# A change to a kernel

A Trainium2 kernel in Tile. Each change is traced through the code before it is run; then its result is given, and at the end why.

## The inputs

From the reference program:

~~~python
D_MODEL = 2048
BATCH = 1
SEQ = 256
DEPTH = 1
D_MIX = D_MODEL
D_SSD = D_MIX // 2
SSD_HEAD_DIM = 64
SSD_HEADS = D_SSD // SSD_HEAD_DIM
SSD_GROUPS = 2
SSD_HEADS_PER_GROUP = SSD_HEADS // SSD_GROUPS
SSD_STATE = 128
SSD_CONV = 5
SSD_CHUNK = 128
SSD_CONV_DIM = D_SSD + 2 * SSD_GROUPS * SSD_STATE
D_POOL = D_MIX - D_SSD
POOL_WINDOWS = (2, 4, 8, 16)
POOL_GROUPS = len(POOL_WINDOWS)
POOL_GROUP_DIM = D_POOL // POOL_GROUPS
D_IN_PROJ = D_SSD + SSD_CONV_DIM + 2 * SSD_HEADS + D_POOL
D_FF = 5632
FFN_CONV = 3
D_PLE = 256
EPS = 1e-6
F32 = jnp.float32
DEPTH_2 = 2
N_MIXERS = 2
N_FOX_LAYERS = (DEPTH_2 + 1) // 2
N_RET_LAYERS = DEPTH_2 // 2
FOX_HEAD_DIM = 128
FOX_HEADS = D_MODEL // FOX_HEAD_DIM
FOX_WIDTH = FOX_HEADS * FOX_HEAD_DIM
FOX_BLOCK = 128
FOX_IN_COLS = 4 * FOX_WIDTH + FOX_HEADS
RET_QK_DIM = 256
RET_HEADS = D_MODEL // RET_QK_DIM
RET_V_DIM = 2 * RET_QK_DIM
RET_QK_WIDTH = RET_HEADS * RET_QK_DIM
RET_V_WIDTH = RET_HEADS * RET_V_DIM
RET_CHUNK = 128
def setup_inputs(seed=0):
    out = dict(first_inputs(seed))
    for name, value in second_inputs(seed + 1).items():
        if name != "x":
            out[name + "_2"] = value
    return out
def setup_inputs(seed=0):
    import zlib
    import numpy as np
    out = dict(_drawn_inputs(seed))
    spreads = {}
    factors = {'mix_norm_pre': 2.675,
     'mix_norm_post': 3.727,
     'ssd_conv_b': 3.243,
     'ssd_norm': 5.015,
     'ffn_norm_pre': 3.505,
     'ffn_norm_post': 4.981,
     'ffn_conv_b': 5.13,
     'ple_norm_pre': 8.0,
     'ple_norm_post': 5.334,
     'fox_q_gain_2': 8.0,
     'fox_k_gain_2': 8.0,
     'ssd_d': 4.978}
    for name, (base, spread) in spreads.items():
        noise = np.random.default_rng([zlib.crc32(name.encode()), seed]).standard_normal(out[name].shape)
        drawn = base * np.exp(spread * noise) if base else spread * noise
        out[name] = __import__('jax').numpy.asarray(drawn.astype(out[name].dtype))
    for name, factor in factors.items():
        out[name] = (out[name] * factor).astype(out[name].dtype)
    return out
~~~

## The kernel

This version passes the check below. Parts that the changes do not touch are left out, as marked.

~~~python
from collections import deque
from contextlib import ExitStack
import numpy as np
import concourse.bass as bass
import concourse.tile as tile
from concourse import mybir
from concourse._compat import with_exitstack
F32 = mybir.dt.float32
F32R = mybir.dt.float32r
AF = mybir.ActivationFunctionType
ALU = mybir.AluOpType
AX = mybir.AxisListType
P = 128
S = 256
D = 2048
NSLOT = 25
NTEMP = 8
NTINY = 14
MAXPAIR = 7
SCHED = [
    ("D0", 0), ("B0", 4), ("A0", 8), ("X0", 8), ("S0", 10), ("S1", 11), ("T0", 11), ("Y0", 12), ("Y1", 12),
    ("S2", 13), ("X1", 13), ("S3", 14), ("Y2", 14), ("S4", 14), ("Y3", 15), ("T1", 15), ("S5", 16), ("S6", 17),
# ... lines 23 to 26 left out
OUT_ORDER = ((2, 0), (3, 0), (2, 1), (3, 1), (0, 0), (0, 1), (1, 0), (1, 1), (2, 2), (3, 2), (0, 2), (1, 2))
LIVE = [
# ... lines 29 to 41 left out
DFF = 5632
ALPHA = 4.0 ** 0.25
def constants():
# ... lines 45 to 69 left out
    decay = np.transpose(dec, (1, 0, 2)).reshape(P, 8 * S).astype(np.float32)
    return {"c_base": c0.astype(np.float32), "c_ssd": c1, "c_rope": rope, "c_decay": decay}
class Stream:
    def __init__(self, k, order):
        self.k, self.order = k, order
        self.raw, self.pair = {}, {}
        self.nload = self.nsplit = self.ndone = 0
        self.live = []
        for n, v in LIVE:
            self.live += [v] * n
        self.live += [LIVE[-1][1]] * (len(order) + 16 - len(self.live))
    def _load(self):
        i = self.nload
        key, parts, kt, n = self.order[i]
        r = self.k.slot([P, kt, n], F32, "raw")
        for dst, src in parts:
            self.k.nc.sync.dma_start(dst(r), src)
        self.raw[i] = r
        self.nload += 1
    def _split(self):
        i = self.nsplit
        if i not in self.raw:
            self._load()
        key, parts, kt, n = self.order[i]
        r = self.raw.pop(i)
        if kt == 16:
            w = self.k.slot([P, kt, 64], F32R, "few")
            if n < 32:
                self.k.nc.vector.tensor_scalar(w[:, :, n : 32], r, 0.0, None, op0=ALU.mult)
            self.k.nc.scalar.activation(w[:, :, :n], r, AF.Copy)
            self.k.nc.vector.tensor_sub(w[:, :, 32 : 32 + n], r, w[:, :, :n].bitcast(F32))
            self.pair[i] = (w, None)
            self.nsplit += 1
            return
        hi = self.k.slot([P, kt, n], F32R, "hi")
        lo = self.k.slot([P, kt, n], F32R, "lo")
        self.k.nc.scalar.activation(hi, r, AF.Copy)
        self.k.nc.vector.tensor_sub(lo, r, hi.bitcast(F32))
        self.pair[i] = (hi, lo)
        self.nsplit += 1
    def fits(self, pairs, raws):
        d = self.ndone
        for t in range(d, d + max(pairs, 1) + 1):
            if self.live[t] + 2 * max(d + pairs - t, 0) + raws + (0 if t < d + pairs else 2) > NSLOT:
                return False
        return True
    def split_fine(self):
        key, parts, kt, n = self.order[0]
        r = self.raw.pop(0)
        hi = self.k.slot([P, kt, n], F32R, "hi")
        lo = self.k.slot([P, kt, n], F32R, "lo")
        self.pair[0] = (hi, lo)
        self.nsplit += 1
        for q in range(kt):
            self.k.nc.scalar.activation(hi[:, q], r[:, q], AF.Copy)
            self.k.nc.vector.tensor_sub(lo[:, q], r[:, q], hi[:, q].bitcast(F32))
            yield
    def pump(self, most=99):
        n = len(self.order)
        while True:
            pairs, raws = self.nsplit - self.ndone, self.nload - self.nsplit
            if self.nload < n and raws < 3 and self.fits(pairs, raws + 1):
                self._load()
            elif most and self.nsplit < n and raws and pairs < MAXPAIR and self.fits(pairs + 1, raws):
                self._split()
                most -= 1
            elif self.nload < n and raws < 4 and self.fits(pairs, raws + 1):
                self._load()
            else:
                return
    def get(self, key, ahead=0, most=2):
        i = self.ndone + ahead
        assert self.order[i][0] == key, (self.order[i][0], key)
        while self.nsplit <= i:
            self._split()
        self.pump(most)
        return self.pair[i]
    def done(self):
        del self.pair[self.ndone]
        self.ndone += 1
class Kern:
    def __init__(self, ctx, tc, a, out):
        self.tc, self.nc, self.a, self.out = tc, tc.nc, a, out
        self.ctx = ctx
        self.pool = ctx.enter_context(tc.tile_pool(name="sb", bufs=1))
        self.psp = ctx.enter_context(tc.tile_pool(name="ps", bufs=8, space=bass.MemoryType.PSUM))
        self.n = 0
        self.fill = deque()
        self.left = 0
        self.later = []
    def nm(self, s):
        self.n += 1
        return f"{s}_{self.n}"
    def slot(self, shape, dt, name):
        return self.pool.tile(shape, dt, name=self.nm(name), tag="slot", bufs=NSLOT)
    def temp(self, shape, name="t", dt=F32):
        return self.pool.tile(shape, dt, name=self.nm(name), tag="temp", bufs=NTEMP)
    def tiny(self, shape, name="q"):
        return self.pool.tile(shape, F32, name=self.nm(name), tag="tiny", bufs=NTINY)
    def keep(self, shape, name, dt=F32):
        return self.pool.tile(shape, dt, name=name, tag=name)
    def ps(self, shape, name="ps"):
        return self.psp.tile(shape, F32, name=self.nm(name), tag="ps")
    def mm(self, o, l, r, start, stop):
        self.nc.tensor.matmul(o, l, r, start=start, stop=stop, skip_group_check=True)
    def tr(self, o, i):
        k = i.shape[0]
        self.nc.tensor.transpose(o, i, self.ident[:k, :k])
    def act(self, o, i, f, **kw):
        self.nc.scalar.activation(o, i, f, **kw)
    def stt(self, o, x, s, y, op0, op1):
        self.nc.vector.scalar_tensor_tensor(o, x, s, y, op0=op0, op1=op1)
    def rstd(self, o, ssum, scale, eps):
        self.act(o, ssum, AF.Sqrt, scale=scale, bias=eps)
        self.nc.vector.reciprocal(o, o)
    def softplus(self, v, n):
        nc = self.nc
        w, u, s, q, r = (self.tiny([P, n], "sp") for _ in range(5))
        self.stt(w, v, -1.0, v, ALU.mult, ALU.max)
        self.act(u, w, AF.Exp, scale=-1.0)
        nc.vector.tensor_scalar(w, u, 2.0, None, op0=ALU.add)
        nc.vector.reciprocal(w, w)
        nc.vector.tensor_mul(s, u, w)
        nc.vector.tensor_mul(q, s, s)
        nc.vector.tensor_scalar(w, q, 1.0 / 19.0, None, op0=ALU.mult)
        for d in (17, 15, 13, 11, 9, 7, 5, 3):
            self.stt(w, w, 1.0 / d, q, ALU.add, ALU.mult)
        self.stt(w, w, 1.0, s, ALU.add, ALU.mult)
        nc.vector.tensor_scalar(r, v, 0.0, None, op0=ALU.max)
        self.stt(r, w, 2.0, r, ALU.mult, ALU.add)
        return r
    def fillers(self, fs, pieces):
        self.fill.extend(fs)
        self.left = pieces
    def defer(self, ticks, f):
        self.later.append([ticks, f])
    def tick(self):
        now = [f for n, f in self.later if n <= 1]
        self.later = [[n - 1, f] for n, f in self.later if n > 1]
        for f in now:
            f()
        if self.fill:
            n = -(-len(self.fill) // max(self.left, 1))
            for _ in range(n):
                self.fill.popleft()()
            self.left -= 1
    def drain(self):
        while self.fill:
            self.fill.popleft()()
    def part_a(self, ps, toks, hi, lo, xs, n, first, last, mid=None):
        kt = len(xs)
        for t in toks:
            o = ps[t][:, :n]
            c = slice(t * P, (t + 1) * P)
            for q in range(kt):
                self.mm(o, xs[q][0][:, c], hi[:, q, :n], first and q == 0, False)
                self.mm(o, xs[q][0][:, c], lo[:, q, :n], False, False)
            if mid:
                mid()
            for q in range(kt):
                self.mm(o, xs[q][1][:, c], hi[:, q, :n], False, last and q == kt - 1)
    def unit_a(self, keys, x, evac, n=512, phased=0, between=None, mid=None):
        W = self.W
        ps = [self.ps([P, 512], "pa") for _ in range(2)]
        m = len(keys)
        np_ = m - phased
        for i in range(np_):
            hi, lo = W.get(keys[i], most=0 if between and not phased and i == 0 else 2)
            self.part_a(ps, (0,), hi, lo, x(i), n, i == 0, i == m - 1)
            if between and not phased and i == 0:
                between()
            self.part_a(ps, (1,), hi, lo, x(i), n, i == 0, i == m - 1)
            W.done()
            if i < m - 1:
                self.tick()
        if phased:
            for j in range(phased):
                i = np_ + j
                hi, lo = W.get(keys[i], ahead=j)
                self.part_a(ps, (0,), hi, lo, x(i), n, i == 0, i == m - 1)
                if j == 0:
                    self.tick()
            evac(0, ps[0])
            if between:
                between()
            for j in range(phased):
                i = np_ + j
                hi, lo = W.pair[W.ndone]
                self.part_a(ps, (1,), hi, lo, x(i), n, i == 0, i == m - 1, mid if j == phased - 1 else None)
                W.done()
                if j < phased - 1:
                    W.pump()
            evac(1, ps[1])
            W.pump(1)
        else:
            W.pump(1)
            evac(0, ps[0])
            self.tick()
            self.defer(1, lambda: evac(1, ps[1]))
            W.pump(1)
            return
        self.tick()
    def unit_b(self, keys, x, evac, nt=4):
        W = self.W
        ps = [self.ps([P, 2, S], "pb") for _ in range((nt + 1) // 2)]
        m = len(keys)
        for i in range(m):
            hi, lo = W.get(keys[i])
            xs = x(i)
            for q in range(len(xs)):
                xh, xl = xs[q]
                for j in range(nt):
                    o = ps[j // 2][:, j % 2]
                    c = slice(j * P, (j + 1) * P)
                    f = i == 0 and q == 0
                    e = i == m - 1 and q == len(xs) - 1
                    self.mm(o, hi[:, q, c], xh, f and j % 2 == 0, False)
                    self.mm(o, hi[:, q, c], xl, False, False)
                    self.mm(o, lo[:, q, c], xh, False, e)
            W.done()
            if i < m - 1:
                self.tick()
        W.pump(1)
        evac(0, ps[0])
        self.tick()
        self.defer(1, lambda: evac(1, ps[1]))
        W.pump(1)
    def rows_b(self, key, x, m):
        W = self.W
        p = self.ps([P, 512], "pr")
        w, _ = W.get(key)
        for q in range(16):
            xh, xl = x(q // 4)[q % 4]
            self.mm(p[: 32 + m, :S], w[:, q, : 32 + m], xh, q == 0, False)
            self.mm(p[: 32 + m, :S], w[:, q, : 32 + m], xl, False, q == 15)
        W.done()
        W.pump()
        t = self.temp([P, S], "rows")
        self.act(t[: 32 + m], p[: 32 + m, :S], AF.Copy)
        return t
    def new_t(self, name):
        return [None] * 4
    def xk(self, xt):
        return lambda i: [(xt[i][:, 0, q], xt[i][:, 1, q]) for q in range(4)]
    def to_t(self, src, xt, t, step=None):
        for i in range(4):
            if step and i:
                next(step)
            p = self.ps([P, 4, P], "tp")
            for q in range(4):
                self.tr(p[:, q], src[:, (4 * i + q) * P : (4 * i + q + 1) * P])
            if xt[i] is None:
                xt[i] = self.slot([P, 2, 4, S], F32R, "xt")
            o = xt[i][:, :, :, t * P : (t + 1) * P]
            self.act(o[:, 0], p, AF.Copy)
            self.nc.vector.tensor_sub(o[:, 1], p, o[:, 0].bitcast(F32))
    def row(self, ap):
        r = self.slot([P, D], F32, "row")
        self.nc.sync.dma_start(r, ap.to_broadcast([P, D]))
        return r
    def evac_rms(self, y, ssq, g, u, t, p):
        c = slice(u * 512, (u + 1) * 512)
        j = self.temp([P, 512], "junk")
        self.act(j, p, AF.Square, accum_out=ssq[:, t, u : u + 1])
        self.nc.vector.tensor_mul(y[t][:, c], p, g[:, c])
    def rms_add(self, h, y, ssq, t):
        r = self.tiny([P, 1], "r")
        self.nc.vector.tensor_reduce(r, ssq[:, t], axis=AX.X, op=ALU.add)
        self.rstd(r, r, 1.0 / D, self.eps6)
        s2 = self.tiny([P, 2], "s2")
        for q in range(2):
            c = slice(q * 1024, (q + 1) * 1024)
            self.stt(h[t][:, c], y[t][:, c], r, h[t][:, c], ALU.mult, ALU.add)
            self.act(y[t][:, c], h[t][:, c], AF.Square, accum_out=s2[:, q : q + 1])
        return s2
    def rms_apply(self, y, h, s2, g, t):
        r = self.tiny([P, 1], "r")
        self.nc.vector.tensor_reduce(r, s2, axis=AX.X, op=ALU.add)
        self.rstd(r, r, 1.0 / D, self.eps6)
        for q in range(2):
            c = slice(q * 1024, (q + 1) * 1024)
            self.stt(y[t][:, c], h[t][:, c], r, g[:, c], ALU.mult, ALU.mult)
    def evac_ln(self, h, bn, u, t, p):
        c = slice(u * 512, (u + 1) * 512)
        self.stt(h[t][:, c], h[t][:, c], ALPHA, p, ALU.mult, ALU.add)
        self.nc.vector.bn_stats(bn[:, t, u], h[t][:, c])
    def ln_apply(self, h, bn, g, b, t, done=None):
        mv = self.tiny([P, 2], "mv")
        self.nc.vector.bn_aggr(mv, bn[:, t])
        r = self.tiny([P, 1], "r")
        self.rstd(r, mv[:, 1:2], 1.0, self.eps5)
        n = 512 if done and t else 1024
        for q in range(0, D, n):
            c = slice(q, q + n)
            self.stt(h[t][:, c], h[t][:, c], mv[:, 0:1], g[:, c], ALU.subtract, ALU.mult)
            self.stt(h[t][:, c], h[t][:, c], r, b[:, c], ALU.mult, ALU.add)
            if done:
                done(t, c)
    def plan(self):
        a = self.a
        order = []
        def mat(name, w, r0, c0, n=512):
            src = w[r0 : r0 + 512, c0 : c0 + n].rearrange("(k p) n -> p k n", p=P)
            order.append(((name, r0, c0), [(lambda r: r, src)], 4, n))
        def full(name, w, c0, rows=range(0, 2048, 512)):
            for r0 in rows:
                mat(name, w, r0, c0)
        w = a["w_in"][0]
        full("w_in", w, 2592)
        full("w_in", w, 2048)
        order.append(("dt", [(lambda r: r, w[:, 2560:2592].rearrange("(k p) n -> p k n", p=P))], 16, 32))
        for c0 in (1024, 1536, 3104, 0):
            full("w_in", w, c0)
        order.append(("pool", [(lambda r: r, a["pool_w"][0].rearrange("g (k p) n -> p (g k) n", p=P))], 8, 256))
        full("w_in", w, 512)
        w = a["w_out"][0]
        for i, u in OUT_ORDER:
            full("w_out", w, 512 * u, (512 * i,))
        full("w_out", w, 1536)
        w = a["w_ffn_up"][0]
        for u in range(11):
            full("up", w, DFF + 512 * u)
            full("up", w, 512 * u)
        w = a["w_ffn_down"][0]
        for u in range(4):
            full("down", w, 512 * u, range(0, DFF, 512))
        for u in range(4):
            src = a["w_ple"][0][:, 512 * u : 512 * u + 512].rearrange("(k p) n -> p k n", p=P)
            order.append((("ple", u), [(lambda r: r, src)], 2, 512))
            full("gate", a["w_ple_gate"][0], 512 * u)
        w = a["fox_w_in_2"][0]
        full("fox", w, 4096)
        order.append(("f", [(lambda r: r, w[:, 8192:8208].rearrange("(k p) n -> p k n", p=P))], 16, 16))
        for g in range(4):
            if g:
                full("fox", w, 4096 + 512 * g)
            full("fox", w, 512 * g)
            full("fox", w, 2048 + 512 * g)
        for g in range(4):
            full("fox", w, 6144 + 512 * g)
        for u in range(4):
            full("fox_out", a["fox_w_out_2"][0], 512 * u)
        w = a["ret_w_in_2"][0]
        def qk(h):
            for r0 in range(0, 2048, 512):
                order.append(
                    (
                        ("qk", r0, h),
                        [
                            (lambda r: r[:, :, 0:256], w[r0 : r0 + 512, 256 * h : 256 * h + 256].rearrange("(k p) n -> p k n", p=P)),
                            (lambda r: r[:, :, 256:512], w[r0 : r0 + 512, 2048 + 256 * h : 2304 + 256 * h].rearrange("(k p) n -> p k n", p=P)),
                        ],
                        4,
                        512,
                    )
                )
        full("ret", w, 4096)
        qk(0)
        for h in range(1, 8):
            full("ret", w, 4096 + 512 * h)
            qk(h)
            full("ret", w, 8192 + 512 * (h - 1))
        full("ret", w, 8192 + 512 * 7)
        for u in range(4):
            full("ret_out", a["ret_w_out_2"][0], 512 * u, range(0, 4096, 512))
        return order
    def keys(self, name, c0, rows=range(0, 2048, 512)):
        return [(name, r0, c0) for r0 in rows]
    def setup(self):
        nc, a = self.nc, self.a
        base = self.keep([P, 272], "base")
        nc.sync.dma_start(base, a["c_base"])
        self.base = base
        self.ident, self.mask = base[:, 0:128], base[:, 128:256]
        self.sel = self.keep([P, 16], "sel", F32R)
        eps = self.keep([P, 2], "eps")
        nc.gpsimd.memset(eps[:, 0:1], 1e-6)
        nc.gpsimd.memset(eps[:, 1:2], 1e-5)
        self.eps6, self.eps5 = eps[:, 0:1], eps[:, 1:2]
        self.act(self.tiny([P, 1], "warm"), self.eps6, AF.Sqrt)
    def vectors(self):
        nc, a, base = self.nc, self.a, self.base
        self.dtb = self.keep([P, 32], "dtb")
        nc.sync.dma_start(self.dtb, a["ssd_dt_bias"].rearrange("o d h -> o (d h)").to_broadcast([P, 32]))
        self.alog = self.keep([P, 32], "alog")
        nc.sync.dma_start(self.alog, a["ssd_a_log"].rearrange("o d h -> o (d h)").to_broadcast([P, 32]))
        self.bf = self.keep([P, 16], "bf")
        nc.sync.dma_start(self.bf, a["fox_b_f_2"].to_broadcast([P, 16]))
        col = self.keep([P, 274], "col")
        self.cols = col
        r = [self.temp([P, P], "vec") for _ in range(4)]
        def vec(d, ap):
            nc.sync.dma_start(d, ap)
        vec(r[0][0:60], a["ssd_conv_w"][0].rearrange("j (i p) -> (j i) p", p=P))
        vec(r[0][60:72], a["ssd_conv_b"].rearrange("o (i p) -> (o i) p", p=P))
        vec(r[0][72:80], a["pool_scale"].rearrange("o (i p) -> (o i) p", p=P))
        vec(r[0][80:88], a["ssd_norm"].rearrange("o (i p) -> (o i) p", p=P))
        dd = self.tiny([P, 2], "dd")
        vec(dd[0:8], a["ssd_d"].rearrange("o (i e) -> (o i) e", e=2))
        vec(r[1][0:88], a["ffn_conv_w"][0, 0:2].rearrange("j (i p) -> (j i) p", p=P))
        vec(r[2][0:44], a["ffn_conv_w"][0, 2:3].rearrange("j (i p) -> (j i) p", p=P))
        vec(r[2][44:88], a["ffn_conv_b"].rearrange("o (i p) -> (o i) p", p=P))
        vec(r[2][88:89], a["fox_q_gain_2"])
        vec(r[2][89:90], a["fox_k_gain_2"])
        def place():
            self.act(self.sel, base[:, 256:272], AF.Copy)
            self.act(r[3][0:8].rearrange("i (e q) -> i e q", e=2), dd[0:8].unsqueeze(2).to_broadcast([8, 2, 64]), AF.Copy)
            p = self.ps([P, 512], "cols")
            self.tr(p[:, 0:88], r[0][:88])
            self.tr(p[:, 88:96], r[3][:8])
            self.tr(p[:, 96:184], r[1][:88])
            self.tr(p[:, 184:274], r[2][:90])
            self.act(col, p[:, :274], AF.Copy)
        self.place = place
        self.cw = lambda j, i: col[:, 12 * j + i : 12 * j + i + 1]
        self.cb = lambda i: col[:, 60 + i : 61 + i]
        self.pscale = lambda i: col[:, 72 + i : 73 + i]
        self.snorm = lambda i: col[:, 80 + i : 81 + i]
        self.dskip = lambda i: col[:, 88 + i : 89 + i]
        self.fw = lambda j, i: col[:, 96 + 44 * j + i : 97 + 44 * j + i]
        self.fb = lambda i: col[:, 228 + i : 229 + i]
        self.qg, self.kg = col[:, 272:273], col[:, 273:274]
    def run(self):
        nc, a = self.nc, self.a
        self.W = Stream(self, self.plan())
        h = [self.slot([P, D], F32, "h") for _ in range(2)]
        gr = self.slot([P, D], F32, "g1")
        nc.sync.dma_start(gr[0:1], a["mix_norm_pre"])
        for t in range(2):
            for q in range(2):
                c = slice(q * 1024, (q + 1) * 1024)
                nc.sync.dma_start(h[t][:, c], a["x"][0, t * P : (t + 1) * P, c])
            if t == 0:
                self.setup()
        one = self.temp([P, P], "one")
        nc.vector.memset(one[0:1], 1.0)
        self.W.pump(0)
        self.vectors()
        gp = [self.ps([P, 512], "g") for _ in range(4)]
        for q in range(4):
            self.mm(gp[q], one[0:1], gr[0:1, 512 * q : 512 * q + 512], True, True)
        xt = self.new_t("xt")
        y = [self.slot([P, D], F32, "y") for _ in range(2)]
        def chain(t):
            s2 = self.tiny([P, 2], "s2")
            for q in range(2):
                c = slice(q * 1024, (q + 1) * 1024)
                self.act(y[t][:, c], h[t][:, c], AF.Square, accum_out=s2[:, q : q + 1])
            r = self.tiny([P, 1], "r")
            nc.vector.tensor_reduce(r, s2, axis=AX.X, op=ALU.add)
            self.rstd(r, r, 1.0 / D, self.eps6)
            for q in range(4):
                c = slice(q * 512, (q + 1) * 512)
                self.stt(y[t][:, c], h[t][:, c], r, gp[q], ALU.mult, ALU.mult)
# ... lines 524 to 533 left out
    def conv5(self, dst, p, i0):
        for j in range(2):
            self.act(dst[:, j], p[:, j], AF.Identity, scale=self.cw(2, i0 + j), bias=self.cb(i0 + j))
        for j in range(2):
            i = i0 + j
            o, s = dst[:, j], p[:, j]
            for k in (0, 1, 3, 4):
                d = k - 2
                lo, hi = max(0, -d), S - max(0, d)
                self.stt(o[:, lo:hi], s[:, lo + d : hi + d], self.cw(k, i), o[:, lo:hi], ALU.mult, ALU.add)
        self.act(dst, dst, AF.Silu)
    def mixer(self, xt, second):
# ... lines 546 to 549 left out
        TL, TG, SG, SL = (cst[:, 128 * i : 128 * i + 128] for i in range(4))
        ones = cst[:, 512:640]
        mx = [None, None]
        def f_u(b, p, u):
# ... lines 554 to 571 left out
            ic = cst[:, 640 + 256 * g : 896 + 256 * g]
            nc.vector.tensor_mul(v, v, ic.unsqueeze(1).to_broadcast([P, 2, S]))
            nc.vector.tensor_sub(v, v, up[:, :, 8:264])
            hi, lo = mx[u][:, 0, 2 * b : 2 * b + 2], mx[u][:, 1, 2 * b : 2 * b + 2]
# ... lines 576 to 578 left out
        def ev_u(t, p):
            ut[t] = self.temp([P, 512], "ut")
            self.act(ut[t], p, AF.Copy)
        def f_ut():
            for b in range(2):
                p = self.ps([P, 2, S], "uT")
                for j in range(2):
                    for t in range(2):
                        self.tr(p[:, j, t * P : (t + 1) * P], ut[t][:, (2 * b + j) * P : (2 * b + j + 1) * P])
                f_u(b, p, 0)
        self.unit_a(self.keys("w_in", 2592), x, ev_u, between=second)
        self.defer(1, self.place)
        self.defer(2, f_ut)
        sm = self.slot([P, 2048], F32, "sm")
        bc = sm[:, 0:1024].rearrange("p (i t) -> p i t", i=4)
# ... lines 594 to 603 left out
        def f_dt():
# ... lines 605 to 608 left out
            v3, p3 = v.rearrange("p (c h) -> p c h", c=2), p[:, 0:128].rearrange("p (c h) -> p c h", c=2)
            nc.vector.tensor_add(v3, p3[:, :, 0:32], self.dtb.unsqueeze(1).to_broadcast([P, 2, 32]))
            nc.vector.tensor_add(v3, p3[:, :, 32:64], v3)
            dt = self.softplus(v, 64)
# ... lines 613 to 615 left out
            self.stt(da.rearrange("p (c h) -> p c h", c=2), dt.rearrange("p (c h) -> p c h", c=2), -1.0,
                     ea.unsqueeze(1).to_broadcast([P, 2, 32]), ALU.mult, ALU.mult)
            st["dt"], st["da"] = dt, da
            nc.vector.tensor_scalar(rr, cst[:, 0:512], 0.0, None, op0=ALU.mult)
            self.act(selp.rearrange("p i (e q) -> p i e q", e=2),
                     self.sel.bitcast(F32).rearrange("p (i e) -> p i e", e=2).unsqueeze(3).to_broadcast([P, 8, 2, 64]), AF.Copy)
        def f_cb():
            p = self.ps([P, 4, P], "cb")
            for g in range(2):
                for c in range(2):
                    self.mm(p[:, 2 * g + c], bc[:, g, c * P : (c + 1) * P], bc[:, 2 + g, c * P : (c + 1) * P], g == 0 and c == 0, True)
            for g in range(2):
                for c in range(2):
                    nc.vector.tensor_mul(cbm[g].rearrange("p (c d l) -> p c d l", c=2, d=2)[:, c],
                                         p[:, 2 * g + c].unsqueeze(1).to_broadcast([P, 2, P]),
                                         cst[:, 0:256].rearrange("p (d l) -> p d l", d=2))
        def f_btok():
            p = self.ps([P, 4, P], "bt")
            for g in range(2):
                for d in range(2):
                    self.tr(p[:, 2 * g + d], bc[:, g, d * P : (d + 1) * P])
            self.act(btok, p.rearrange("p a b -> p (a b)"), AF.Copy)
# ... lines 638 to 661 left out
        def f_xdt(g):
# ... lines 663 to 665 left out
            for c in range(2):
                p = self.ps([P, 4, P], "xt")
                for i in range(4):
                    self.tr(p[:, i], xs[:, 4 * g + i, c * P : (c + 1) * P])
                for d in range(2):
                    s = dt[:, 32 * c + 16 * d + 8 * g : 32 * c + 16 * d + 8 * g + 8]
                    nc.vector.tensor_mul(xd[:, 2 * c + d].rearrange("p (h q) -> p h q", h=8),
                                         p.rearrange("p a (e q) -> p (a e) q", e=2),
                                         s.unsqueeze(2).to_broadcast([P, 8, 64]))
            dx = [self.temp([P, 512], "dx") for _ in range(2)]
            for d, k in ((0, 0), (1, 3)):
                s = dte[:, 16 * d + 8 * g : 16 * d + 8 * g + 8]
                nc.vector.tensor_mul(dx[d].rearrange("p (h q) -> p h q", h=8),
                                     xd[:, k].rearrange("p (h q) -> p h q", h=8),
                                     s.unsqueeze(2).to_broadcast([P, 8, 64]))
            st["dx"] = dx
        def f_state(g):
            for d, o in ((0, stf), (1, stb)):
                p = self.ps([P, 512], "st")
                self.mm(p, btok[:, 256 * g + 128 * d : 256 * g + 128 * d + 128], st["dx"][d], True, True)
                self.act(o, p, AF.Copy)
        def f_seg(i):
            ac = st["ac"]
            m = []
            for h in (2 * i, 2 * i + 1):
                p = self.ps([P, 512], "seg")
                self.mm(p, self.sel[:112, h : h + 1].to_broadcast([112, P]), rr[:112], True, True)
                e = self.temp([P, 512], "e")
                for c in range(2):
                    for d in range(2):
# ... lines 696 to 702 left out
            self.mm(p[:, :S], selp[:112, i], rr[:112, 128:384], True, True)
            eo = self.temp([P, S], "eo")
            self.act(eo, p[:, :S], AF.Exp)
            st["m", i], st["eo", i] = m, eo
        def f_y(i):
# ... lines 708 to 711 left out
            for e in range(2):
                o = p[64 * e : 64 * e + 64]
                for c in range(2):
                    for d in range(2):
                        self.mm(o[:, c * P : (c + 1) * P], xd[:, 2 * c + d, 128 * j + 64 * e : 128 * j + 64 * e + 64],
                                m[e][:, (2 * c + d) * P : (2 * c + d + 1) * P], c == 0 and d == 0, d == 1)
            self.mm(p[:, 256:384], stb[:, 128 * j : 128 * j + 128], bc[:, 2 + g, 0:128], False, True)
            self.mm(p[:, 384:512], stf[:, 128 * j : 128 * j + 128], bc[:, 2 + g, 128:256], False, True)
            nc.vector.tensor_mul(eo, p[:, 256:512], eo)
            nc.vector.tensor_add(eo, p[:, 0:256], eo)
            v = xs[:, i]
            self.stt(v, v, self.dskip(i), eo, ALU.mult, ALU.add)
        def f_gate(i):
            v = xs[:, i]
            nc.vector.tensor_mul(v, v, zt[i // 4][:, i % 4])
            sq = self.temp([P, S], "sq")
            self.act(sq, v, AF.Square)
            st["sq", i] = sq
        def f_ssq(i):
            g, j = i // 4, i % 4
            if j == 0:
                st["ssq", g] = self.ps([P, 512], "ssq")
            self.mm(st["ssq", g][:, :S], ones, st.pop(("sq", i)), j == 0, j == 3)
        def f_norm(g):
            rs = self.temp([P, S], "rs")
            self.rstd(rs, st["ssq", g][:, :S], 1.0 / 512.0, self.eps6)
            nc.vector.tensor_mul(xs[:, 4 * g : 4 * g + 4], xs[:, 4 * g : 4 * g + 4], rs.unsqueeze(1).to_broadcast([P, 4, S]))
            yt[g] = self.slot([P, 2, 4, S], F32R, "yt")
            for j in range(4):
                i = 4 * g + j
                hi, lo = yt[g][:, 0, j], yt[g][:, 1, j]
                self.act(hi, xs[:, i], AF.Copy, scale=self.snorm(i))
                self.stt(lo, xs[:, i], self.snorm(i), hi.bitcast(F32), ALU.mult, ALU.subtract)
        zt = [None, None]
        def f_z(b, p, u):
            if b == 0:
                zt[u] = self.slot([P, 4, S], F32, "zt")
            self.act(zt[u][:, 2 * b : 2 * b + 2], p, AF.Silu)
        def f_pool(g):
            whi, wlo = st["pool"]
            p = self.ps([P, 2, S], "pool")
            for o in range(2):
                for k in range(2):
                    xh, xl = mx[g // 2][:, 0, 2 * (g % 2) + k], mx[g // 2][:, 1, 2 * (g % 2) + k]
                    c = slice(o * P, (o + 1) * P)
                    self.mm(p[:, o], whi[:, 2 * g + k, c], xh, o == 0 and k == 0, False)
                    self.mm(p[:, o], whi[:, 2 * g + k, c], xl, False, False)
                    self.mm(p[:, o], wlo[:, 2 * g + k, c], xh, False, k == 1)
            if g % 2 == 0:
                yt[2 + g // 2] = self.slot([P, 2, 4, S], F32R, "yt")
# ... lines 762 to 766 left out
        steps = {"D": lambda i: f_dt(), "B": lambda i: (f_cb(), f_btok()), "A": lambda i: f_acum(), "X": f_xdt, "S": f_seg,
                 "T": f_state, "Y": f_y, "G": f_gate, "Q": f_ssq, "N": f_norm}
        def ticks(a, n):
            return [lambda t=t: [steps[k[0]](int(k[1:])) for k, v in SCHED if v == t] for t in range(a, a + n)]
        xs = self.slot([P, 8, S], F32, "xs")
        def unit_x(u):
            self.unit_b(self.keys("w_in", 1024 + 512 * u), x,
                        lambda b, p: self.conv5(xs[:, 4 * u + 2 * b : 4 * u + 2 * b + 2], p, 4 * u + 2 * b))
        self.fillers(ticks(0, 4), 4)
        unit_x(0)
# ... lines 777 to 791 left out
        ps = {}
# ... lines 793 to 814 left out
        def end(t, p):
            self.evac_rms(y, ssq, g, 3, t, p)
            s2 = self.rms_add(h, y, ssq, t)
            self.rms_apply(y, h, s2, g2, t)
        self.xt = xt = self.new_t("xt")
        self.unit_a(self.keys("w_out", 1536), yk, end, phased=4, mid=lambda: self.to_t(y[0], xt, 0))
        self.y = y
    def ffn(self):
        nc, a, W = self.nc, self.a, self.W
        h, y, xt = self.h, self.y, self.xt
        x = self.xk(xt)
        hs = []
        for u in range(11):
            val = [None, None]
            if u == 0:
                vt = [None, None]
                def ev(t, p):
                    vt[t] = self.temp([P, 512], "vt")
                    self.act(vt[t], p, AF.Copy)
                def vtr():
                    for b in range(2):
                        val[b] = self.ps([P, 2, S], "val")
                    for t in range(2):
                        for j in range(4):
                            self.tr(val[j // 2][:, j % 2, t * P : (t + 1) * P], vt[t][:, j * P : (j + 1) * P])
                self.unit_a(self.keys("up", DFF), x, ev, phased=4, between=lambda: self.to_t(y[1], xt, 1))
                del y
                self.y = None
                self.defer(1, vtr)
            else:
                def ev(b, p, val=val):
                    val[b] = p
# ... lines 847 to 849 left out
            def eg(b, p, u=u, hu=hu, val=val):
                t = self.temp([P, 2, S], "g")
                for j in range(2):
                    i = 4 * u + 2 * b + j
# ... lines 854 to 865 left out
        self.xt = None
# ... lines 867 to 874 left out
        def end(t, p):
            self.evac_rms(y, ssq, g, 3, t, p)
            s2 = self.rms_add(h, y, ssq, t)
            self.rms_apply(y, h, s2, g2, t)
        pt = self.temp([P, 2, S], "p")
        nc.sync.dma_start(pt, a["p"][0, 0].rearrange("(t p) c -> p t c", p=P))
        self.pp = pp = self.slot([P, 2, 2, S], F32R, "pT")
        def f_p():
            p = self.ps([P, 2, S], "pT")
            for k in range(2):
                for t in range(2):
                    self.tr(p[:, k, t * P : (t + 1) * P], pt[:, t, k * P : (k + 1) * P])
            self.act(pp[:, 0], p, AF.Copy)
            nc.vector.tensor_sub(pp[:, 1], p, pp[:, 0].bitcast(F32))
        self.defer(2, f_p)
        self.xt = xt = self.new_t("xt")
        self.unit_a(self.keys("down", 1536, rows), hk, end, phased=4, mid=lambda: self.to_t(y[0], xt, 0))
        self.y = y
    def ple(self):
        nc, a, W = self.nc, self.a, self.W
        h, y = self.h, self.y
        xt, pp = self.xt, self.pp
# ... lines 897 to 901 left out
        self.xt = xt2 = self.new_t("xt")
        def first():
            self.to_t(y[1], xt, 1)
        for u in range(4):
# ... lines 906 to 909 left out
            def ev(t, p, u=u, pl=pl):
                if not gp:
                    gp.append(self.row(a["ple_norm_post"]))
                c = slice(u * 512, (u + 1) * 512)
                s = self.temp([P, 512], "sig")
                self.act(s, p, AF.Sigmoid)
                nc.vector.tensor_mul(yn[t][:, c], s, pl[t])
# ... lines 917 to 929 left out
    def fox(self):
        nc, a, W = self.nc, self.a, self.W
        h = self.h
        xt = self.xt
        x = self.xk(xt)
        vo, qt, kt, yt = {}, {}, {}, {}
        cr = self.slot([P, 512], F32R, "crow")
        tri = self.temp([P, 256], "tri")
        nc.sync.dma_start(tri[:, 0:128], a["c_ssd"][:, 0:128])
        nc.sync.dma_start(tri[:, 128:256], a["c_ssd"][:, 512:640])
        fr = {}
        def ev_v(g):
            def ev(t, p):
                if t == 0:
                    vo[g] = self.slot([P, 2, 2, 512], F32, "vo")
                self.act(vo[g][:, 0, t], p, AF.Copy)
            return ev
        def ev_qk(d, g, gain, scale):
            st = {}
            def ev(t, p):
                if t == 0:
                    d[g] = self.slot([P, 2, 4, S], F32R, "qk")
                sq = self.tiny([P, 4], "sq")
                j = self.temp([P, 512], "junk")
                for e in range(4):
                    c = slice(e * P, (e + 1) * P)
# ... lines 956 to 959 left out
                nc.vector.tensor_mul(j.rearrange("p (e q) -> p e q", e=4), p.rearrange("p (e q) -> p e q", e=4),
                                     sq.unsqueeze(2).to_broadcast([P, 4, P]))
                st[t] = j
                if t == 1:
                    self.defer(3, tp)
            def tp():
                for t in range(2):
                    pt = self.ps([P, 4, P], "qT")
                    for e in range(4):
                        self.tr(pt[:, e], st[t][:, e * P : (e + 1) * P])
                    hi, lo = d[g][:, 0, :, t * P : (t + 1) * P], d[g][:, 1, :, t * P : (t + 1) * P]
                    self.act(hi, pt, AF.Copy, scale=gain)
                    self.stt(lo, pt, gain, hi.bitcast(F32), ALU.mult, ALU.subtract)
                st.clear()
            return ev
        def f_lf():
            p = self.ps([P, 512], "fT")
            for t in range(2):
                self.tr(p[:, 48 * t : 48 * t + 48], fr["f"][:48, t * P : (t + 1) * P])
            v = self.tiny([P, 32], "v")
            v3, p3 = v.rearrange("p (c h) -> p c h", c=2), p[:, 0:96].rearrange("p (c h) -> p c h", c=2)
            nc.vector.tensor_add(v3, p3[:, :, 0:16], self.bf.unsqueeze(1).to_broadcast([P, 2, 16]))
            self.stt(v3, p3[:, :, 32:48], -1.0, v3, ALU.mult, ALU.subtract)
            lf = self.softplus(v, 32)
            nc.vector.tensor_scalar(lf, lf, -1.0, None, op0=ALU.mult)
            fr["lf"] = lf
# ... lines 986 to 1002 left out
        def f_s(n):
# ... lines 1004 to 1007 left out
            for t in range(2):
# ... lines 1009 to 1012 left out
                self.mm(o, q[:, 1, e, qs], k[:, 0, e], False, False)
                self.mm(o, so.to_broadcast([48, P]), cr[:48, 256:512], False, True)
            w = self.temp([P, 2, S], "w")
            mx = self.tiny([P, 2], "mx")
            nc.vector.tensor_tensor_reduce(w[:, 0, 0:P], p[:, 0, 0:P], self.mask, op0=ALU.add, op1=ALU.max, scale=1.0,
# ... lines 1018 to 1031 left out
        def f_pt(n):
            w = fr.pop(("w", n))
            p = self.ps([P, 512], "pT")
            self.tr(p[:, 0:128], w[:, 0, 0:P])
            self.tr(p[:, 128:256], w[:, 1, 0:P])
            self.tr(p[:, 256:384], w[:, 1, P:S])
            t = self.temp([P, 384], "pt")
            self.act(t, p[:, 0:384], AF.Copy)
            fr["pt", n] = t
        def f_o(n):
            g, e = n // 4, n % 4
            t = fr.pop(("pt", n))
            c = slice(e * P, (e + 1) * P)
            p = self.ps([P, 512], "o")
            self.mm(p[:, 0:256], vo[g][:, 0, 0, c], t[:, 0:256], True, False)
            self.mm(p[:, 128:256], vo[g][:, 0, 1, c], t[:, 256:384], False, True)
            self.act(vo[g][:, 1, e // 2, (e % 2) * S : (e % 2 + 1) * S], p[:, 0:256], AF.Copy)
        def att(g):
            ns = range(4 * g, 4 * g + 4)
            fs = []
            for n in ns:
                fs.append(lambda n=n: f_s(n))
                if n > ns[0]:
                    fs.append(lambda n=n: f_pt(n - 1))
                if n > ns[0] + 1:
                    fs.append(lambda n=n: f_o(n - 2))
            fs += [lambda: f_pt(ns[3]), lambda: f_o(ns[2]), lambda: f_o(ns[3])]
            return fs
        for g in range(4):
            self.unit_a(self.keys("fox", 4096 + 512 * g), x, ev_v(g), phased=0 if g else 4,
                        between=None if g else lambda: self.to_t(h[1], xt, 1))
            if g == 0:
                fr["f"] = self.rows_b("f", x, 16)
                self.defer(2, f_lf)
                self.defer(4, f_c)
            else:
                self.drain()
# ... lines 1069 to 1071 left out
        def ev_g(g):
            def ev(b, p):
                if b == 0:
                    yt[g] = self.slot([P, 2, 4, S], F32R, "yt")
                t = self.temp([P, 2, S], "sg")
                self.act(t, p, AF.Silu)
                nc.vector.tensor_mul(t, t, vo[g][:, 1, b].rearrange("p (e q) -> p e q", e=2))
                hi, lo = yt[g][:, 0, 2 * b : 2 * b + 2], yt[g][:, 1, 2 * b : 2 * b + 2]
                self.act(hi, t, AF.Copy)
                nc.vector.tensor_sub(lo, t, hi.bitcast(F32))
            return ev
        self.left = 3
        for g in range(4):
# ... lines 1085 to 1090 left out
        self.xt = xt2 = self.new_t("xt")
# ... lines 1092 to 1095 left out
            def ev(t, p, u=u):
                self.evac_ln(h, bn, u, t, p)
                if u == 3:
                    self.ln_apply(h, bn, gr, br, t)
            self.unit_a(self.keys("fox_out", 512 * u), yk, ev, phased=4 if u == 3 else 0,
                        mid=(lambda: self.to_t(h[0], xt2, 0)) if u == 3 else None)
    def ret(self):
        nc, a, W = self.nc, self.a, self.W
        h = self.h
        xt = self.xt
# ... lines 1106 to 1113 left out
        def ev_v(n):
            def ev(t, p):
                if t == 0:
                    vo[n] = self.slot([P, 2, 2, 512], F32R, "v")
                self.act(vo[n][:, 0, t], p, AF.Copy)
                nc.vector.tensor_sub(vo[n][:, 1, t], p, vo[n][:, 0, t].bitcast(F32))
            return ev
        def ev_qk(n):
            def ev(b, p):
                if b == 0:
                    qk[n] = self.slot([P, 2, 4, S], F32R, "qk")
                A = self.temp([P, 2, S], "ra")
                B = self.temp([P, 2, S], "rb")
                nc.vector.tensor_mul(A, p, cs)
                nc.vector.tensor_mul(B, p, sn)
                nc.vector.tensor_sub(A[:, 0], A[:, 0], B[:, 1])
                nc.vector.tensor_add(A[:, 1], A[:, 1], B[:, 0])
                hi, lo = qk[n][:, 0, 2 * b : 2 * b + 2], qk[n][:, 1, 2 * b : 2 * b + 2]
                self.act(hi, A, AF.Copy)
                nc.vector.tensor_sub(lo, A, hi.bitcast(F32))
            return ev
        def f_s(n):
            w = qk.pop(n)
            p = self.ps([P, 2, S], "s")
            for t in range(2):
                ks = slice(t * P, (t + 1) * P)
                for j in range(2):
                    o = p[:, t]
                    self.mm(o, w[:, 0, 2 + j, ks], w[:, 0, j], t == 0 and j == 0, False)
                    self.mm(o, w[:, 0, 2 + j, ks], w[:, 1, j], False, False)
                    self.mm(o, w[:, 1, 2 + j, ks], w[:, 0, j], False, j == 1)
            s = self.temp([P, 384], "s")
            nc.vector.tensor_mul(s[:, 0:256], p[:, 0], dec[:, n])
            nc.vector.tensor_mul(s[:, 256:384], p[:, 1, P:S], dec[:, n, 0:P])
            sh, sl = self.temp([P, 384], "sh", F32R), self.temp([P, 384], "sl", F32R)
            self.act(sh, s, AF.Copy)
            nc.vector.tensor_sub(sl, s, sh.bitcast(F32))
# ... lines 1151 to 1169 left out
        def ev_g(n):
            st = {}
            def ev(t, p):
                j = self.temp([P, 512], "sg")
                self.act(j, p, AF.Silu)
                nc.vector.tensor_mul(j, j, fr["o", n][:, t])
                st[t] = j
                if t == 1:
                    del fr["o", n]
                    self.defer(2, tp)
            def tp():
                yt[n] = self.slot([P, 2, 4, S], F32R, "yt")
                for t in range(2):
                    pt = self.ps([P, 4, P], "yT")
                    for e in range(4):
                        self.tr(pt[:, e], st[t][:, e * P : (e + 1) * P])
                    hi, lo = yt[n][:, 0, :, t * P : (t + 1) * P], yt[n][:, 1, :, t * P : (t + 1) * P]
                    self.act(hi, pt, AF.Copy)
                    nc.vector.tensor_sub(lo, pt, hi.bitcast(F32))
                st.clear()
            return ev
        for n in range(8):
            self.unit_a(self.keys("ret", 4096 + 512 * n), x, ev_v(n), phased=0 if n else 4,
                        between=None if n else lambda: self.to_t(h[1], xt, 1))
            self.unit_b([("qk", r0, n) for r0 in range(0, 2048, 512)], x, ev_qk(n))
            self.defer(2, lambda n=n: f_s(n))
            self.defer(4, lambda n=n: f_o(n))
            if n:
                self.unit_a(self.keys("ret", 8192 + 512 * (n - 1)), x, ev_g(n - 1))
# ... lines 1199 to 1202 left out
        def store(t, c):
            nc.sync.dma_start(self.out[0, t * P : (t + 1) * P, c], h[t][:, c])
        rows = range(0, 4096, 512)
        for u in range(4):
            def ev(t, p, u=u):
                self.evac_ln(h, bn, u, t, p)
                if u == 3:
                    self.ln_apply(h, bn, gr, br, t, store)
            self.unit_a(self.keys("ret_out", 512 * u, rows), yk, ev, phased=4 if u == 3 else 0)
@with_exitstack
def build(ctx: ExitStack, tc: tile.TileContext, aps, out):
    ctx.enter_context(tc.manual_schedule())
    Kern(ctx, tc, aps, out).run()
_INS = [
# ... lines 1217 to 1222 left out
def kernel(**inputs):
# ... lines 1224 to 1228 left out
    aps = {
        n: nc.dram_tensor(f"in_{n}", v.shape, mybir.dt.from_np(v.dtype), kind="ExternalInput").ap()
        for n, v in arrays.items()
    }
    out = nc.dram_tensor("out_0_dram", (1, S, D), F32, kind="ExternalOutput").ap()
    with tile.TileContext(nc) as tc:
        build(tc, aps, out)
    r = _run(nc, [{f"in_{n}": v for n, v in arrays.items()}], core_ids=[0])
    return r.results[0]["out_0_dram"]
~~~

## The check

Each version is built for the chip and then run in the instruction-level simulator with its race detector on. The run must end, and the outputs must be finite and agree with the reference within bounds. A version can fail by a data race, a semaphore race, a deadlock, NaN or inf, wrong values, a read of memory that it has not written, or a refusal by the build. The simulator fills memory that was never written with NaN and refuses most reads of bytes that still belong to an earlier tile. Tile gives a tile its slot at its first write; tiles of one tag take their slots in the order in which the code first writes them, while other ready work may be reordered; a deadlock over slots is found when the kernel is built.

## Change 1, to the kernel above

~~~diff
--- before.py
+++ after.py
@@ -271,35 +271,40 @@
         self.tick()
     def unit_b(self, keys, x, evac, nt=4):
         W = self.W
-        ps = [self.ps([P, 2, S], "pb") for _ in range((nt + 1) // 2)]
+        ps = [self.ps([P, 2, S], "pb") for _ in range(nt)]
         m = len(keys)
         for i in range(m):
             hi, lo = W.get(keys[i])
             xs = x(i)
             for q in range(len(xs)):
-                xh, xl = xs[q]
+                xh, _, both = xs[q]
                 for j in range(nt):
-                    o = ps[j // 2][:, j % 2]
                     c = slice(j * P, (j + 1) * P)
                     f = i == 0 and q == 0
                     e = i == m - 1 and q == len(xs) - 1
-                    self.mm(o, hi[:, q, c], xh, f and j % 2 == 0, False)
-                    self.mm(o, hi[:, q, c], xl, False, False)
-                    self.mm(o, lo[:, q, c], xh, False, e)
+                    self.mm(ps[j][:, 0], lo[:, q, c], xh, f, False)
+                    self.mm(ps[j], hi[:, q, c], both, False, e)
             W.done()
             if i < m - 1:
                 self.tick()
         W.pump(1)
-        evac(0, ps[0])
+        def out(b):
+            t = self.temp([P, 2, S], "pbs")
+            for j in range(2):
+                o = ps[2 * b + j]
+                self.act(t[:, j], o[:, 1], AF.Copy)
+                self.nc.vector.tensor_add(t[:, j], o[:, 0], t[:, j])
+            evac(b, t)
+        out(0)
         self.tick()
-        self.defer(1, lambda: evac(1, ps[1]))
+        self.defer(1, lambda: out(1))
         W.pump(1)
     def rows_b(self, key, x, m):
         W = self.W
         p = self.ps([P, 512], "pr")
         w, _ = W.get(key)
         for q in range(16):
-            xh, xl = x(q // 4)[q % 4]
+            xh, xl, _ = x(q // 4)[q % 4]
             self.mm(p[: 32 + m, :S], w[:, q, : 32 + m], xh, q == 0, False)
             self.mm(p[: 32 + m, :S], w[:, q, : 32 + m], xl, False, q == 15)
         W.done()
@@ -310,7 +315,7 @@
     def new_t(self, name):
         return [None] * 4
     def xk(self, xt):
-        return lambda i: [(xt[i][:, 0, q], xt[i][:, 1, q]) for q in range(4)]
+        return lambda i: [(xt[i][:, 0, q], xt[i][:, 1, q], xt[i][:, :, q]) for q in range(4)]
     def to_t(self, src, xt, t, step=None):
         for i in range(4):
             if step and i:
~~~

### Trace

**Step 1. The hunks.**
- `unit_b`: the "pb" tiles go from two to `nt` = 4, each [P,2,S] fp32, one 2 KiB bank of tag "ps" (bufs=8).
- Its inner loop: three 256-column matmuls become one of 256 columns and one of 512, with a new moving operand `both`.
- Its tail: `out(b)` writes a new tile of tag "temp" (bufs=8), then calls `evac(b, t)`. `out(0)` runs before the unit's last tick and `out(1)` at the next tick.
- `rows_b`: it unpacks a triple.
- `xk`: it returns triples, the third being `xt[i][:, :, q]`.

**Step 2. Is the new matmul legal and is the sum right?**
`xt[i]` is [P,2,4,S], so `[:, :, q]` is [128,2,256] with partitions from dim 0 and a middle step of 1024 elements. The output `ps[j]` is [128,2,256], 512 fp32, exactly one bank.

At i=0, q=0, `lo*xh` goes to `ps[j][:, 0]` with start=True for every j, each j in its own bank. The Trainium skill (PSUM) says that `first_mm` clears the bits of the whole bank. `hi*both` without start then adds on columns 0-255, whose bits are set, and overwrites columns 256-511, whose bits are clear.

At a middle trip (i=2, q=1, j=3) both add. At the last, i=3, q=3, the full write ends the chain. Column half 0 holds lo·xh + hi·xh and half 1 holds hi·xl. Their sum is the old value, so the numbers hold.

**Step 3. Is the evacuation legal?**
`self.act(t[:, j], o[:, 1], AF.Copy)` reads PSUM on ScalarE. `tensor_add(t[:, j], o[:, 0], t[:, j])` has one PSUM input and one SBUF input, within the one-PSUM-input rule. Both engines touch bank `2b+j`, but the add needs the copy's `t[:, j]`, and Tile tracks that dependence. `t` is fully written for j=0 and 1 before `evac` reads it. This closes.

**Step 4. Do the triples break a reader?**
`part_a` uses `xs[q][0]` and `xs[q][1]`, and `rows_b` and `unit_b` unpack three. `f_pool` reads `mx`, not `xk`. The assignment of `x` in `mixer` falls in left-out lines, so a hand-written pair there cannot be excluded. The printed `x = self.xk(xt)` in `ffn` and `fox` gives triples.

**Step 5. Do eight banks suffice?**
After one `unit_b`, `out(0)` frees two banks and two wait for the next tick. The next `unit_b`'s first key opens four: 6 in all. A held "ssq" bank makes 7, and both groups would make 8.

In `ffn` at u=0, `val` holds 2 beside the gate's 4. In the next unit's first key, 4 new, 2 old and `val[1]` make 7. Fillers run in `tick` after the deferred evacuations. No printed point exceeds 8.

**Step 6. Who keeps the new temp?**
In `ffn`, `val[b] = p` now keeps a temp rather than a bank until `eg` reads it. Two such, one gate "pbs" and one "g" make 4 of 8; the rest of `eg` is left out. In `ret`, `ev_qk` adds A and B to "pbs", making 3. `conv5` reads `p` and takes no temp. These places leave room where visible.

**Step 7. Do the mixer's fillers leave a temp free when `out` runs?**
Holders of tag "temp":
- `f_xdt` takes two `dx` (`st["dx"] = dx`), read last by `f_state` ("T").
- `f_seg(i)` takes two `e`, one per head, and one `eo`, stored by `st["m", i], st["eo", i] = m, eo`. `f_y(i)` reads `m[e]` in 128-column quarters up to 512, which matches the 512-wide `e`. The append is in left-out lines, but this width and the two-entry index fit it. So each open S holds 3 until its Y.

From SCHED:
- t=8: X0 gives 2. t=10: S0 gives 5. t=11: S1 gives 8, then T0 leaves 6.
- t=12: Y0 and Y1 leave 0.
- t=13: S2 and X1 give 3+2 = 5.
- t=14: S3 gives 8, Y2 leaves 5, S4 gives 8.
- t=15: Y3 and T1 come only here.

So between tick 14 and tick 15 all 8 slots are held: S3's 3, S4's 3 and X1's 2. The old code stayed at exactly 8 in this gap.

**Step 8. Does an `out` fall in that gap?**
`ticks(0, 4)` is spread over the four ticks of `unit_x(0)`: three after keys 0, 1 and 2, and one after the evacuation. The plan's order after it is 1536, 3104, 0, with 4 keys each. At four ticks a unit, ticks 4-7, 8-11 and 12-15 belong to these; the calls are left out, but the SCHED numbers and `f_z(b, p, u)`'s (b, p) signature fit `unit_b` for column 0.

Its ticks 12, 13 and 14 come inside the key loop. Then `out(0)` runs, and only afterwards `self.tick()` runs t=15. The old call `f_z(0, ps[0], 0)` wrote only the "zt" slot and took no temp. The new one first writes "pbs", a ninth temp.

**Step 9. Can the releases overtake it?**
The slots free after `f_y(3)`'s reads, `f_state(1)`'s reads or `f_y(4)`'s, all coded later. In `f_y(3)`, `tensor_mul(eo, ...)` sits on VectorE behind the `tensor_add` of `out(0)`, which waits on the ScalarE copy that has no slot. The copies of `f_state` sit on ScalarE behind that same copy. The Trainium skill (PSUM) calls the ScalarE and VectorE queues strict FIFO.

`build` enters `tc.manual_schedule()`, which points to code order. In that order the slot never frees, although the matmuls of T1 alone could release `dx` if PE were allowed to run ahead of the blocked allocation.

**Step 10. Is tick 12 tight as well?**
Six temps stay from S0 and S1 when the deferred `out(1)` of unit 3104 runs ahead of Y0 and Y1. "pbs" makes 7 of 8. This is tight, but a ninth temp is not shown.

**Step 11. Weighing.**
The arithmetic, bank use and operand rules hold. The temp tag does not: after S4 at t=14 all eight slots are occupied, and `out(0)` asks for a ninth ahead of the Y3 and T1 that would release any. The slot wait should be found as a cycle when the kernel is built. The remaining doubt is the left-out tick alignment and whether PE's work could be taken ahead. The forecast is a deadlock over temp slots.

Verdict before the run: it deadlocks (chance of passing: 12 in 100).

### Result

The version passed the check. It also gave the right result on a Trainium2 chip.

## Why change 1 passed

A near version was refused by the build:

~~~text
AssertionError: Matmult output 0 (pb_71_371): the access pattern [[512, 128], [0, 2], [1, 256]] ([step, count] pairs, steps in elements) names some elements more than once. No semaphore wait can go between two writes of one instruction, and bass does not define which of them stays (an accumulating DMA loses additions). Name each element once, or split the instruction into several, each waiting for the one before to complete.
  line 528, in run: self.mixer(xt, lambda: self.to_t(y[1], xt, 1))
  line 594, in mixer: self.unit_b(self.keys("w_in", 2048), x, lambda b, p: self.conv5(bc[:, 2 * b : 2 * b + 2], p, 8 + 2 * b))
[cut]
~~~

From that version to this one:

~~~diff
--- before.py
+++ after.py
@@ -272,5 +272,5 @@
     def unit_b(self, keys, x, evac, nt=4):
         W = self.W
-        ps = [self.ps([P, 2, S], "pb") for _ in range((nt + 1) // 2)]
+        ps = [self.ps([P, 2, S], "pb") for _ in range(nt)]
         m = len(keys)
         for i in range(m):
@@ -278,19 +278,25 @@
             xs = x(i)
             for q in range(len(xs)):
-                xh, both = xs[q][0], xs[q][2]
+                xh, _, both = xs[q]
                 for j in range(nt):
-                    o = ps[j // 2][:, j % 2]
                     c = slice(j * P, (j + 1) * P)
                     f = i == 0 and q == 0
                     e = i == m - 1 and q == len(xs) - 1
-                    self.mm(o, lo[:, q, c], xh, f and j % 2 == 0, False)
-                    self.mm(o.unsqueeze(1).to_broadcast([P, 2, S]), hi[:, q, c], both, False, e)
+                    self.mm(ps[j][:, 0], lo[:, q, c], xh, f, False)
+                    self.mm(ps[j], hi[:, q, c], both, False, e)
             W.done()
             if i < m - 1:
                 self.tick()
         W.pump(1)
-        evac(0, ps[0])
+        def out(b):
+            t = self.temp([P, 2, S], "pbs")
+            for j in range(2):
+                o = ps[2 * b + j]
+                self.act(t[:, j], o[:, 1], AF.Copy)
+                self.nc.vector.tensor_add(t[:, j], o[:, 0], t[:, j])
+            evac(b, t)
+        out(0)
         self.tick()
-        self.defer(1, lambda: evac(1, ps[1]))
+        self.defer(1, lambda: out(1))
         W.pump(1)
     def rows_b(self, key, x, m):
@@ -299,5 +305,5 @@
         w, _ = W.get(key)
         for q in range(16):
-            xh, xl = x(q // 4)[q % 4][:2]
+            xh, xl, _ = x(q // 4)[q % 4]
             self.mm(p[: 32 + m, :S], w[:, q, : 32 + m], xh, q == 0, False)
             self.mm(p[: 32 + m, :S], w[:, q, : 32 + m], xl, False, q == 15)
~~~

The likeliest place to break is the merged product: hi·xh and hi·xl now leave one matmul and must still be summed. `self.mm(ps[j], hi[:, q, c], both, False, e)` writes [P,2,S], 2 × 256 = 512 different fp32 elements, one full bank. The two halves meet only later, in `tensor_add(t[:, j], o[:, 0], t[:, j])`.

The near version tried to sum inside the instruction, with `o.unsqueeze(1).to_broadcast([P, 2, S])` as output. That is the `[0, 2]` pair in the message's access pattern: each of 256 elements named twice in one write. The rule that one instruction must name each output element once comes from the message.

The full-bank output needs `for _ in range(nt)`, one tile per j. The flags stay right: `self.mm(ps[j][:, 0], lo[:, q, c], xh, f, False)` starts first in each bank. By the PSUM skill page it clears the whole bank's bits, so the next matmul adds on columns 0–255 and overwrites stale data on 256–511. Each sum is then lo·xh + hi·xh + hi·xl, as before. `out` reads one PSUM input per VectorE instruction and fills both halves of `t` before `evac`. The simulator run and the chip run both agree.

The trace in hindsight. Step 9 went wrong, and Step 11 rested on it. Step 7's count of eight temps before tick 15 recounts correctly from the printed SCHED, if each S keeps its two `e` and its `eo`, which left-out lines decide. Step 9 then let a slot free only behind `tensor_mul(eo, ...)` or the copies of `f_state`.

That treats all three tiles of an S alike. In `f_y` the two `m[e]` tiles are printed only as matmul operands, and `st["dx"][d]` in `f_state` likewise; only `eo` waits for VectorE. TensorE has its own instruction stream, so Y3's matmuls need not stand behind the blocked ScalarE copy, and their end can release a slot for "pbs". Step 9 saw this for `dx` and then dismissed it on the name `manual_schedule()`, which no printed line explains. That this release is what carried the build is likely; no run shows the slot order.

Step 10's pressure at tick 12 caused no failure either. Steps 2 and 3 were right and closed the numerical risk, though Step 2 did not ask whether the output names each element once.

To carry over. When a change adds a tile to a full tag, follow each held tile to its own last reader and that reader's engine before calling a cycle. When two products are merged into one matmul, check that its output names each element once and that the halves are added afterwards.
